# A change to a kernel

A Trainium2 kernel in raw Bass. Each change is traced through the code before it is run; then its result is given, and at the end why.

## The inputs

From the reference program:

~~~python
D_MODEL = 1024
BATCH = 1
SEQ = 512
DEPTH = 1
D_MIX = D_MODEL
HEAD_DIM = 64
GDN_HEADS = (D_MIX // 2) // HEAD_DIM
GDN_WIDTH = GDN_HEADS * HEAD_DIM
CONV_K = 4
CHUNK = 64
SWA_Q_HEADS = (D_MIX // 2) // HEAD_DIM
SWA_KV_HEADS = 2
SWA_GROUP = SWA_Q_HEADS // SWA_KV_HEADS
SWA_Q_WIDTH = SWA_Q_HEADS * HEAD_DIM
SWA_KV_WIDTH = SWA_KV_HEADS * HEAD_DIM
WINDOW = 128
BLOCK = 128
ROPE_THETA = 10000.0
N_GROUPS = 4
EXPERTS_PER_GROUP = 8
N_EXPERTS = N_GROUPS * EXPERTS_PER_GROUP
TOP_K = 2
D_EXPERT = D_MODEL // 4
EPS = 1e-6
IN_WIDTHS = (GDN_WIDTH, GDN_WIDTH, GDN_WIDTH, GDN_WIDTH, GDN_HEADS, GDN_HEADS,
             SWA_Q_WIDTH, SWA_KV_WIDTH, SWA_KV_WIDTH)
IN_WIDTH = sum(IN_WIDTHS)
MIX_OUT_WIDTH = GDN_WIDTH + SWA_Q_WIDTH
HEAD_DIM_2 = 128
HEADS_PER_GROUP = 4
DILATED_GROUPS = ((128, 1), (512, 4), (2048, 16))
N_GROUPS_2 = 3
N_ATTN_HEADS = N_GROUPS_2 * HEADS_PER_GROUP
ATTN_QKV_WIDTH = N_ATTN_HEADS * HEAD_DIM_2
BAND_BLOCK = 128
LRU_WIDTH = D_MODEL
def setup_inputs(seed=0):
    out = dict(first_inputs(seed))
    for name, value in second_inputs(seed + 1).items():
        if name != "x":
            out[name + "_2"] = value
    return out
def setup_inputs(seed=0):
    import zlib
    import numpy as np
    out = dict(_drawn_inputs(seed))
    spreads = {}
    factors = {'q_norm': 5.17,
     'k_norm': 5.405,
     'sinks': 63.76,
     'b_group': 22.529,
     'b_router': 7.832,
     'lru_b_x_2': 8.0,
     'lru_b_a_2': 8.0,
     'ffn2_norm_post_2': 3.785}
    for name, (base, spread) in spreads.items():
        noise = np.random.default_rng([zlib.crc32(name.encode()), seed]).standard_normal(out[name].shape)
        drawn = base * np.exp(spread * noise) if base else spread * noise
        out[name] = __import__('jax').numpy.asarray(drawn.astype(out[name].dtype))
    for name, factor in factors.items():
        out[name] = (out[name] * factor).astype(out[name].dtype)
    return out
~~~

## The kernel

This version passes the check below. Parts that the changes do not touch are left out, as marked.

~~~python
from contextlib import ExitStack
import numpy as np
import concourse.bass as bass
from concourse import mybir
F32 = mybir.dt.float32
F32R = mybir.dt.float32r
I32 = mybir.dt.int32
U32 = mybir.dt.uint32
BF16 = mybir.dt.bfloat16
ALU = mybir.AluOpType
ACT = mybir.ActivationFunctionType
AX_X = mybir.AxisListType.X
P = 128
T = 512
D = 1024
NT = T // P
KD = D // P
# ... lines 18 to 39 left out
def constants():
# ... lines 41 to 60 left out
    parts["before"] = (p < c)
# ... lines 62 to 92 left out
def build(nc, a, const_dram, out):
    ctx = ExitStack()
    with ctx:
# ... lines 96 to 102 left out
        SUCCESSOR = {
            "d_scores": ("w_scores", 16), "d_s_taken": ("w_s_taken", 16), "d_max": ("w_max", 16),
            "d_p": ("w_p", 16), "d_p_turned": ("w_p_turned", 16), "d_pT": ("w_pT_ready", 16),
            "d_values": ("w_values", 16), "d_o_taken": ("w_o_taken", NT), "d_ps0": ("g_turned", 4 * c),
            "d_taken0": ("g_T_even", v), "d_taken1": ("g_T_odd", v), "d_v_taken": ("g_T1", v),
            "d_vT_turned": ("z_taken", 1),
            "mix_high": ("r_gmax", 1), "mix_low": ("r_gexp", 1), "mix_raw0": ("r_M", 1), "mix_raw1": ("r_ranks", 1),
# ... lines 110 to 116 stand in the diff
            "c_diff": ("g_U", v), "c_exp": ("g_Grow", v), "attn_ready": ("g_oroot", 1), "attn_turned": ("w_turned", 1),
            "attnT_ready": ("w_kT", 1), "rec_ready": ("w_qk", 1),
            "m_sigmoids": ("g_roots", 1), "l_mixed": ("g_diff", v), "l_rec": ("g_decay", v),
            "rec_high": ("w_squares", 1),
            "rest_low": ("btab_ones", 1),
# ... lines 122 to 130 left out
        def before(name):
            return SUCCESSOR[name][1] if name in SUCCESSOR else 0
        def S(name):
            if name in SUCCESSOR:
                return S(SUCCESSOR[name][0])
            if name not in sems:
                sems[name] = ctx.enter_context(nc.semaphore(name))
            return sems[name]
        tally = {}
        def nxt(e, name, by=1):
            key = (str(e.engine), name)
            tally[key] = tally.get(key, before(name)) + by
            e.wait_ge(S(name), tally[key])
# ... lines 144 to 167 left out
        HID = NFF * T
# ... lines 169 to 172 left out
        for name, shape in tensors[:-1] + [("hid_high", [P, HID]), ("hid_low", [P, HID]), ("between", [P, HI_AT - 2 * HID]),
                                           ("hT_high", [P, KD * T])]:
            split[name] = typed.enter_context(nc.sbuf_tensor(name + "_split", shape, F32R))
# ... lines 176 to 180 left out
        bank = [ctx.enter_context(nc.psum_tensor(f"bank{i}", [P, 512], F32)) for i in range(8)]
        def region(at, width, pattern=None, base=None, **kw):
            r = (A if base is None else base)[:, at:at + width]
# ... lines 184 to 195 left out
        FIRST = {}
# ... lines 197 to 235 left out
        def load(sp, first, count):
            for i in range(first, first + count):
                if i >= RING:
                    sp.wait_ge(S("slots_used"), i - RING + 1)
# ... lines 240 to 354 left out
        def act_ada2(act, u):
            if u % 2 == 0:
                nxt(act, "ada_ps")
                act.activation(ada_row[0:1, :], bank[7][0:1, 0:256], ACT.Copy).then_inc(S("ada_taken"), 1)
        def pe_ada2_turn(pe, u):
# ... lines 360 to 369 left out
            if u % 2 == 1:
                mm.then_inc(S("slots_used"), 2)
            if u == 15:
                pe.drain().then_inc(S("ada_turned"), 1)
        def dve_ada2_part(dve, u):
# ... lines 375 to 378 left out
            if u % 2 == 0:
                dve.wait_ge(loaded[s % RING], 16 * (s // RING + 1))
                if i >= 2:
                    dve.wait_ge(S("slots_used"), FIRST["ada2"] + 2 * i - 2)
# ... lines 383 to 391 left out
        def act_norm(act, junk, scale, shift, mod_first=False):
            for t in range(NT):
                act.activation(junk, X[:, t, :], ACT.Square, accum_out=ss[:, t:t + 1])
                act.drain()
                act.activation(rstd[:, t:t + 1], ss[:, t:t + 1], ACT.Sqrt, bias=eps, scale=1.0 / D)\
# ... lines 397 to 399 left out
            for k in range(0, KD, 2):
                nxt(act, "x_turned", 2 if k else 1)
                i = act.activation(hT[:, k, :], bank[k][:, :], ACT.Identity, bias=shift[:, k:k + 1],
                                   scale=scale[:, k:k + 1])
            tally[(str(act.engine), "x_turned")] += 1
            i.then_inc(S("hT_even"), 1)
        def dve_xn(dve, xn):
            for t in range(NT):
                nxt(dve, "rms_ready")
                dve.reciprocal(ss[:, t:t + 1], rstd[:, t:t + 1])
                dve.drain()
                dve.tensor_scalar(xn[:, t, :], X[:, t, :], ss[:, t:t + 1], None, ALU.mult).then_inc(S("xn_ready"), 1)
        def dve_norm(dve, xn, scale, shift):
            dve_xn(dve, xn)
            dve_scale(dve, scale, shift)
        def dve_scale(dve, scale, shift):
            for k in range(1, KD, 2):
                nxt(dve, "x_turned", 2)
                i = dve.tensor_scalar(hT[:, k, :], bank[k][:, :], scale[:, k:k + 1], shift[:, k:k + 1],
                                      ALU.mult, ALU.add)
            i.then_inc(S("hT_odd"), 1)
        def pe_turn(pe, src, ready):
            nxt(pe, *ready)
            for t in range(NT):
                if t and ready[0] == "xn_ready":
                    nxt(pe, *ready)
# ... lines 426 to 457 left out
        def pe_gemm_t(pe, s, nk, rhs, banks, ready, free=None):
# ... lines 459 to 461 left out
            for j in range(n // P):
                if free is not None:
# ... lines 464 to 467 left out
                if j < n // P - 1:
                    mm.then_inc(S(ready), 1)
            return mm
        def pe_gemm_n(pe, s, lhs, banks):
            for half in range(2):
# ... lines 473 to 478 left out
                mm.then_inc(S("slots_used"), 1)
        def tokens(k, t):
            return hT[:, k, t * P:(t + 1) * P]
        def pe_proj1(pe):
# ... lines 483 to 496 left out
            mm.then_inc(S("slots_used"), 1)
            for i in range(NM // 2):
# ... lines 499 to 509 left out
                mm.then_inc(S("slots_used"), 1)
# ... lines 511 to 515 left out
        def act_proj1(act):
# ... lines 517 to 522 left out
            for m in range(NM):
# ... lines 524 to 526 left out
                else:
                    act.wait_ge(S("slots_used"), FIRST["qkv"] + i + 1)
                if m >= 2:
                    nxt(act, "conv_done")
                act.activation(convin[:, j, 3:3 + T], bank[j][:, :], ACT.Copy).then_inc(S("conv_in"), 1)
                if m >= 2:
                    act.activation(convT[:, m - 2, :], convacc[:, j, :], ACT.Silu).then_inc(S("silu_done"), 1)
                if m == 2:
                    nxt(act, "w_ss")
                    act.activation(w_r, w_ss, ACT.Sqrt, bias=eps, scale=1.0 / HD).then_inc(S("w_roots"), 1)
# ... lines 537 to 540 left out
                if m == 4:
                    nxt(act, "g_abs")
                    act.activation(g_e, g_s, ACT.Exp, scale=-1.0).then_inc(S("g_exp"), 1)
# ... lines 544 to 561 left out
        def dve_proj1(dve):
            dve.memset(convin[:, :, 0:3], 0.0)
            dve.wait_ge(S("slots_used"), FIRST["sq"] + 2)
# ... lines 565 to 570 left out
            dve.wait_ge(S("slots_used"), FIRST["skv"] + 1)
# ... lines 572 to 574 left out
            for m in range(NM):
# ... lines 576 to 580 left out
                if m == 2:
                    nxt(dve, "w_roots")
                    dve.reciprocal(w_ss, w_r).then_inc(S("w_recip"), 1)
# ... lines 584 to 591 left out
        def dve_z(dve):
            dve.wait_ge(S("slots_used"), FIRST["z"] + 2)
# ... lines 594 to 1013 left out
        def pe_out_gdn(pe, t, c):
            rc = slice(64 * c, 64 * c + 64)
            pe.wait_ge(S("g_vnew"), 2 * t + c + 1)
# ... lines 1017 to 1025 left out
            mm.then_inc(S("g_out"), 1)
        def pe_w_gdn(pe, u):
            t, g = u // 2, u % 2
            r = slice(64 * g, 64 * g + 64)
            if g == 0:
                if t:
                    pe.wait_ge(S("g_o_taken"), 2 * t)
# ... lines 1033 to 1042 left out
        def pe_gdn(pe):
            for s in range(N_STEP):
# ... lines 1045 to 1087 left out
                for u in units(s, L0, L0 + 4):
                    lv = phase(u, s) - L0
                    pe.wait_ge(S("g_Ml"), XAT[u, lv])
                    if lv:
                        pe.wait_ge(S("g_Tm"), TM_AT[u, lv] + before("g_Tm"))
# ... lines 1093 to 1105 left out
            pe.wait_ge(S("g_o_taken"), N_UNIT)
        def act_gdn(act):
            for s in range(N_STEP):
                b = b_step(s)
                if b is not None:
                    t, c = b[0], b[1] // 2
                    rc = slice(64 * c, 64 * c + 64)
                    if b[1] % 2 == 0:
                        act.wait_ge(S("g_v"), 2 * t + c + 1)
                        act.activation(vnew[rc, c, :], bank[6][rc, :], ACT.Copy).then_inc(S("g_vnew"), 1)
                    else:
                        act.wait_ge(S("g_out"), 2 * t + c + 1)
                        act.activation(mixed[rc, t, 0:512], bank[7][rc, :], ACT.Copy).then_inc(S("g_o_taken"), 1)
# ... lines 1119 to 1127 left out
                for u in units(s, L0 + 1, L0 + 4):
                    act.wait_ge(S("g_Tt"), TM_AT[u, phase(u, s) - L0] + before("g_Tt"))
                    act.activation(flat(Tm[u % 2]), bank_a(u)[:, :], ACT.Copy).then_inc(S("g_Tm"), 1)
                for u in units(s, TURN, GROW):
                    p, t = phase(u, s), u // 2
                    if p < GROW and u % 2 == 0:
# ... lines 1134 to 1136 left out
                        act.activation(flat((kT, qT)[p]), bank_a(u)[:, :], ACT.Copy).then_inc(S("g_T_even"), 1)
                    if p == GROW:
                        act.wait_ge(S("g_diff"), u + 1)
                        act.activation(DT[u % 2], DT[u % 2], ACT.Exp).then_inc(S("g_decay"), 1)
                for u in units(s, L0, L0 + 4):
# ... lines 1142 to 1145 left out
                    act.activation(flat(Xs[u % 2]), bank_a(u)[:, :], ACT.Copy).then_inc(S("g_Xs"), 1)
# ... lines 1147 to 1164 left out
        def dve_gdn(dve):
            for s in range(N_STEP):
                b = b_step(s)
                if b is not None and b[1] % 2 == 1:
                    t, c = b[0], b[1] // 2
                    dve.wait_ge(S("g_out"), 2 * t + c + 1)
# ... lines 1171 to 1181 left out
                if w is not None and w % 2 == 0:
                    t = w // 2
                    dve.wait_ge(S("g_turned"), TURN_AT[t, "qg"])
                    if t:
                        dve.wait_ge(S("g_out"), 2 * t)
                    dve.tensor_copy(flat(qgT), bank[6][:, :]).then_inc(S("g_T_odd"), 1)
                for u in units(s, TURN, X1):
# ... lines 1189 to 1201 left out
                    if p == KQ:
# ... lines 1203 to 1216 left out
                        dve.tensor_tensor(tt, four(ident), ml, ALU.subtract).then_inc(S("g_T1"), 1)
                    if p == X1:
                        dve.wait_ge(S("g_kq"), u + 1)
                        if t >= 2:
                            dve.wait_ge(S("g_out"), 2 * t - 2)
# ... lines 1222 to 1226 left out
                        dve.tensor_tensor(Tm[u % 2], four(ident), bank_b(u)[:, :].rearrange("p (j c) -> p j c", c=P),
                                          ALU.subtract).then_inc(S("g_T"), 1)
# ... lines 1229 to 1234 left out
        def act_gdn_end(act):
            act.drain()
            act.activation(squares[:, :, 0:512], mixed[:, :, 0:512], ACT.Square).then_inc(S("g_osq"), 1)
# ... lines 1238 to 1284 left out
        def pe_down(pe, name, n_slots_, lhs):
            for i in range(n_slots_):
# ... lines 1287 to 1295 left out
                mm.then_inc(S("slots_used"), 1)
        def dve_out1(dve):
            dve.wait_ge(S("slots_used"), FIRST["w_out"] + 4)
# ... lines 1299 to 1439 left out
        def act_route(act):
# ... lines 1441 to 1446 left out
            act.activation(r_w2, r_m2, ACT.Exp).then_inc(S("r_wexp"), 1)
            act_h2(act, 3)
            act_h2(act, 0)
            for k in range(KD):
                nxt(act, "m_x_ps", 2 if k else 1)
                act.activation(m_xT[:, k, 0:512], bank[2 * k % 8][:, :], ACT.Copy).then_inc(S("m_x_even"), 1)
            nxt(act, "m_x_ps")
            for n in range(0, 8, 2):
                s = (2 + n) % 8
                nxt(act, "r_C_turned", 2 if n else 1)
                act.activation(m_GT[:, s, :], bank[s][:, :], ACT.Copy).then_inc(S("r_CT_even"), 1)
# ... lines 1458 to 1467 left out
        def dve_route(dve):
# ... lines 1469 to 1493 left out
            dve.tensor_tensor(r_m2, r_m2, r_m1, ALU.subtract).then_inc(S("r_diff"), 1)
# ... lines 1495 to 1541 left out
            dve.tensor_tensor(r_wl, r_w, r_wh.bitcast(F32), ALU.subtract).then_inc(S("w_split"), 1)
# ... lines 1543 to 1578 left out
        def sp_moe_first(sp):
            sp.wait_ge(S("slots_used"), MOE_AT)
# ... lines 1581 to 1725 left out
        def sp_more(sp):
            nxt(sp, "h2_ready", NT)
            def body(n):
# ... lines 1729 to 1732 left out
                sp.wait_ge(S("w_row_ps"), 2 + before("w_row_ps"))
# ... lines 1734 to 1795 left out
        def act_moe_end(act):
            for half in range(2):
                for s in range(8):
                    nxt(act, "m_y_turned")
                    act.activation(y_high[:, s, 512 * half:512 * half + 512], bank[s % 4][:, :], ACT.Copy)\
                       .then_inc(S("y_high"), 1)
        def dve_moe_end(dve):
# ... lines 1803 to 1808 left out
            for half in range(2):
                for s in range(8):
                    nxt(dve, "y_high")
                    dve.tensor_tensor(y_low[half][s], bank[s % 4][:, :],
                                      y_high[:, s, 512 * half:512 * half + 512].bitcast(F32), ALU.subtract)\
# ... lines 1814 to 1846 left out
        def raw(n):
            return ring[:, n % 3, :]
        def high(n):
            return split["ring"][:, 3 + n % 3, :]
        def low(n):
            return split["ring"][:, n % 3, :]
        def sp_ffn(sp, tag):
            f = FIRST[tag]
            wg, wu = a[f"{tag}_w_gate_2"][0], a[f"{tag}_w_up_2"][0]
            def load_slot(n, it, src):
                sp.dma_start(raw(n).rearrange("p (k n) -> p k n", n=src.shape[-1]),
                             src.rearrange("(k p) n -> p k n", p=P)).then_inc(S(f"{tag}_raw{n % 3}"), 16)
            for jj in range(3):
                sp.wait_ge(S("slots_used"), f if tag == "ffn1" else f + jj - 2)
                load_slot(jj, 0, (wg, wu)[jj % 2][:, 256 * (jj // 2):256 * (jj // 2) + 256])
            for jj in range(3, 6):
                sp.wait_ge(S("slots_used"), f + jj - 2)
                load_slot(jj, 0, (wg, wu)[jj % 2][:, 256 * (jj // 2):256 * (jj // 2) + 256])
            with sp.Fori(1, ROUNDS) as it:
                for jj in range(6):
                    sp.wait_ge(S("slots_used"), 6 * it + (f + jj - 2))
                    load_slot(jj, it, (wg, wu)[jj % 2][:, bass.ds(768 * it + 256 * (jj // 2), 256)])
            for n in range(6 * ROUNDS, F_SLOTS):
                sp.wait_ge(S("slots_used"), f + n - 2)
# ... lines 1871 to 1875 left out
        def act_high(act, tag, n, it=0):
            act.wait_ge(S(f"{tag}_raw{n % 3}"), 32 * it + (16 * (n // 3 + 1) + before(f"{tag}_raw{n % 3}")))
            act.activation(high(n), raw(n), ACT.Copy).then_inc(S(f"{tag}_high"), 1)
        def pool_ffn(pool, tag):
            def one(n, it=0):
                pool.wait_ge(S(f"{tag}_high"), 6 * it + n + 1 + before(f"{tag}_high"))
                pool.tensor_tensor(low(n), raw(n), high(n).bitcast(F32), ALU.subtract)\
# ... lines 1883 to 1888 left out
        def pool_low(pool, tag, n):
            pool.wait_ge(S(f"{tag}_high"), n + 1 + before(f"{tag}_high"))
            pool.tensor_tensor(low(n), raw(n), high(n).bitcast(F32), ALU.subtract).then_inc(S(f"{tag}_low"), 1)
        def three(pe, dst, left, right, start, stop):
            for n, (l, r) in enumerate(((0, 0), (0, 1), (1, 0))):
                mm = pe.matmul(dst, left[l], right[r], start=start and n == 0, stop=stop and n == 2)
            return mm
        def pe_ffn(pe, tag):
            f = FIRST[tag]
            def parts(n, cols):
                return [x.rearrange("p (k n) -> p k n", n=cols) for x in (high(n), low(n))]
            def pair(pp, it):
                for which in range(2):
                    n = 2 * pp + which
                    pe.wait_ge(S(f"{tag}_low"), 6 * it + (n + 1) + before(f"{tag}_low"))
                    w = parts(n, 256)
                    for j in range(2):
                        if which == 0:
                            pe.wait_ge(S(f"{tag}_free"), 6 * it + (2 * pp + j + 1) + before(f"{tag}_free"))
# ... lines 1908 to 1911 left out
                        if j == 1:
                            mm.then_inc(S("slots_used"), 1)
# ... lines 1914 to 1920 left out
            pe.wait_ge(S(f"{tag}_free"), NFF + 3 + before(f"{tag}_free"))
            def down(i):
                n = 2 * NPAIRS + i
                pe.wait_ge(S(f"{tag}_low"), n + 1 + before(f"{tag}_low"))
# ... lines 1925 to 1930 left out
            for i in range(NPAIRS - 2):
# ... lines 1932 to 1936 left out
                mm.then_inc(S("slots_used"), 1)
            w = [down(NPAIRS - 2), down(NPAIRS - 1)]
            for t in range(NT):
# ... lines 1940 to 1945 left out
                else:
                    mm.then_inc(S("slots_used"), 2)
# ... lines 1948 to 1955 left out
        def act_ffn(act, tag):
            f = FIRST[tag]
            def unit(u, it):
                if u % 2 == 0:
                    act.wait_ge(S(f"{tag}_gu"), 3 * it + (u // 2 + 1) + before(f"{tag}_gu"))
                else:
                    act.wait_ge(S("slots_used"), 6 * it + (f + u + 1))
                act.wait_ge(S(f"{tag}_free"), 6 * it + (u + 2) + before(f"{tag}_free"))
# ... lines 1964 to 1977 left out
        def dve_ffn(dve, tag):
            dve.drain().then_inc(S(f"{tag}_free"), 3)
            def unit(u, it):
                dve.wait_ge(S(f"{tag}_sg"), 6 * it + (u + 1) + before(f"{tag}_sg"))
# ... lines 1982 to 1987 left out
                dve.tensor_tensor(at[1], hid, at[0].bitcast(F32), ALU.subtract).then_inc(S(f"{tag}_free"), 1)
# ... lines 1989 to 1994 left out
        def act_rows_in(act, post_name, pre_name, after=None):
            if after is not None:
                act.wait_ge(S("slots_used"), after)
            for dst, name in ((post, post_name), (pre, pre_name)):
                if name is not None:
                    act.dma_start(dst, a[name][0:1, :].broadcast_to([P, D])).then_inc(S("post_loaded"), 16)
# ... lines 2001 to 2004 left out
        def act_post(act, t, last):
            if t < NT - 1:
                nxt(act, "tile_done")
            else:
                act.wait_ge(S("slots_used"), last)
# ... lines 2010 to 2014 left out
            act.activation(f_r[:, 1, t:t + 1], f_r[:, 0, t:t + 1], ACT.Sqrt, bias=eps, scale=1.0 / D)\
               .then_inc(S("f_root"), 1)
        def act_rms(act, t):
            act.activation(junkf, X[:, t, :].rearrange("p (k n) -> p k n", k=KD), ACT.Square, accum_out=ss[:, t:t + 1])
            act.drain()
            act.activation(rstd[:, t:t + 1], ss[:, t:t + 1], ACT.Sqrt, bias=eps, scale=1.0 / D).then_inc(S("rms_ready"), 1)
        def act_xT(act, t, at=ALL_BANKS):
            nxt(act, "x_turned")
            for half in range(2):
                i = act.activation(split_at(hT_hi, t, half), turned_of(t, half, at), ACT.Copy)
# ... lines 2025 to 2045 left out
        def dve_post_scale(dve, t):
# ... lines 2047 to 2053 left out
            dve.reciprocal(f_r[:, 0, t:t + 1], f_r[:, 1, t:t + 1])
# ... lines 2055 to 2057 left out
        def dve_unit(dve, t):
            nxt(dve, "rms_ready")
            dve.reciprocal(ss[:, t:t + 1], rstd[:, t:t + 1])
# ... lines 2061 to 2064 left out
        def dve_xT(dve, t, at=ALL_BANKS):
            nxt(dve, "xT_high")
            for half in range(2):
                i = dve.tensor_tensor(split_at(hT_lo, t, half), turned_of(t, half, at),
                                      split_at(hT_hi, t, half).bitcast(F32), ALU.subtract)
# ... lines 2070 to 2141 left out
        MIX = FIRST["q0"]
        N_MIX = FIRST["ffn2"] - MIX
        XR, GL0, LRU, ATTN, GL1, YR, REC_W, OUT2 = (FIRST[n] - MIX for n in ("xr", "gl0", "lru", "attn", "gl1", "yr", "rec", "w_out2"))
        SPLIT = [n for n in range(N_MIX) if not LRU <= n < GL1]
        QKV_SLOTS = XR
        def sp_mix(sp):
            for n in range(N_MIX):
                sp.wait_ge(S("slots_used"), MIX + n - 2)
                src = SLOTS[MIX + n]
                cols = src.shape[-1]
                sp.dma_start(raw(n)[:, 0:src.shape[1] * cols].rearrange("p (k n) -> p k n", n=cols), src)\
                  .then_inc(S(f"mix_raw{n % 3}"), 16)
        def mix_high(act, n):
            if n in SPLIT:
                act_high(act, "mix", n)
        def mix_low(pool, n):
            pool.wait_ge(S("mix_high"), SPLIT.index(n) + 1 + before("mix_high"))
            pool.tensor_tensor(low(n), raw(n), high(n).bitcast(F32), ALU.subtract).then_inc(S("mix_low"), 1)
        def mix_parts(pe, n):
            pe.wait_ge(S("mix_low"), SPLIT.index(n) + 1 + before("mix_low"))
            return [x.rearrange("p (k n) -> p k n", n=256) for x in (high(n), low(n))]
        def mix_raw(pe, n):
# ... lines 2164 to 2178 stand in the diff
            else:
                e.wait_ge(S("slots_used"), MIX + n + 1)
        def unphased(x, dil):
            return x.rearrange("p (d l) -> p l d", d=dil)
        def qkv_place(n, j):
            g, name, i = n // 6, n % 6 // 2, n % 2
            dst = (d_q[g], d_k[g], d_vT)[name]
            return unphased(dst[:, 2 * i + j, :], DILATIONS[g]), DILATIONS[g]
# ... lines 2187 to 2229 left out
        def pe_step(pe, step):
# ... lines 2231 to 2237 left out
            for do, lag in ((pe_scores, 0), (pe_p_turn, 1), (pe_values, 2)):
                u = at_step(step - lag)
                if u is not None:
# ... lines 2241 to 2243 left out
        def pe_mix(pe):
            nxt(pe, "hT_low", NT)
            for n in range(GL0):
                w = mix_parts(pe, n)
                for j in range(2):
                    pe_half(pe, n, j, w, hT_hi, hT_lo)
                    pe_step(pe, 2 * n + j)
            for n in range(GL0, LRU):
                w = mix_parts(pe, n)
                for j in range(2):
                    pe_half(pe, n, j, w, hT_hi, hT_lo)
            pe_combine(pe)
            pe_lru(pe)
            pe_attn(pe)
            for n in range(GL1, REC_W):
                w = mix_parts(pe, n)
                for j in range(2):
# ... lines 2261 to 2270 stand in the diff
            nxt(act, "d_max")
            for n, h in enumerate(hs):
                p = Pd[:, u % 2, n * w:(n + 1) * w]
                act.activation(p, p, ACT.Exp, bias=d_nmx[:, 4 * u + n:4 * u + n + 1],
                               accum_out=record(u)[:, 516 + h:517 + h])
            act.drain().then_inc(S("d_p"), 1)
        def turned_copy(act, u):
# ... lines 2278 to 2282 left out
            act.activation(PdT[:, u % 2, 0:n], bank[4 + u % 2][:, 0:n], ACT.Copy)
            act.drain().then_inc(S("d_pT"), 1)
        def act_step(act, step):
            u = at_step(step - 1)
            if u is not None:
                turned_copy(act, u)
            u = at_step(step)
            if u is not None:
                exps(act, u)
        def act_mix(act):
            mix_high(act, 1)
            act_coefficients(act)
            for n in range(GL0):
                mix_high(act, n + 2)
                for j in range(2):
                    if n < XR:
                        if j == 0:
                            if n == XR - 2:
                                for i in range(4):
                                    act.wait_ge(S(f"rec_stored{i}"), 16 + before(f"rec_stored{i}"))
                            half_ready(act, n, 0)
                            place_, dil = qkv_place(n, 0)
                            act.activation(place_, bank[0][:, :].rearrange("p (l d) -> p l d", d=dil), ACT.Copy)\
                               .then_inc(S("d_taken0"), 1)
                    else:
                        m = 2 * (n - XR) + j
                        half_ready(act, n, j)
                        if m >= 2:
                            act.wait_ge(S("l_conv"), m - 1 + before("l_conv"))
                        act.activation(l_in[:, j, 3:3 + T], bank[j][:, :], ACT.Copy).then_inc(S(f"d_taken{j}"), 1)
                    act_step(act, 2 * n + j)
            for n in range(GL0, LRU):
                mix_high(act, n + 2)
# ... lines 2316 to 2321 left out
            for n in range(GL1 - 2, GL1):
                mix_high(act, n + 2)
            act_roots(act)
            for n in range(GL1, YR):
                mix_high(act, n + 2)
                for j in range(2):
                    act_gate(act, n, j, g_b(2 * (n - GL1) + j))
            for n in range(YR, REC_W):
                mix_high(act, n + 2)
                for j in range(2):
                    m = 2 * (n - YR) + j
# ... lines 2333 to 2352 stand in the diff
        def dve_values(dve, g):
            nxt(dve, "d_vT_turned")
            for t in range(NT):
                i = dve.tensor_copy(d_v[g][:, t, :], bank[2 + t][:, :])
            i.then_inc(S("d_v_taken"), 1)
        def dve_scores(dve, u):
# ... lines 2359 to 2369 left out
            if g == 2:
                dve.wait_ge(S(f"rec_stored{i}"), 16 + before(f"rec_stored{i}"))
# ... lines 2372 to 2380 left out
        def dve_step(dve, step):
# ... lines 2382 to 2384 left out
            if u is not None:
                dve_scores(dve, u)
            u = at_step(step - 2)
            if u is not None:
                dve_outputs(dve, u)
        def dve_conv(dve, m):
            j = m % 2
            if j == 0:
                dve.wait_ge(S("d_taken0"), SPLIT.index(XR + m // 2) + 1 + before("d_taken0"))
            else:
                dve.wait_ge(S("d_taken1"), SPLIT.index(XR + m // 2) + 1 + before("d_taken1"))
            dve.tensor_scalar(l_xc[:, m, :], l_in[:, j, 3:3 + T], col2("conv_w_2", 24 + m),
                              col2("conv_b_2", m), ALU.mult, ALU.add)
            for tap in range(3):
                dve.drain()
                dve.scalar_tensor_tensor(l_xc[:, m, :], l_in[:, j, tap:tap + T], col2("conv_w_2", 8 * tap + m),
                                         l_xc[:, m, :], ALU.mult, ALU.add)
            dve.drain().then_inc(S("l_conv"), 1)
        def dve_mix(dve):
            for n in range(GL0):
                for j in range(2):
# ... lines 2406 to 2408 left out
                    if n < XR and j == 1:
                        if n == XR - 2:
                            for i in range(4):
                                dve.wait_ge(S(f"rec_stored{i}"), 16 + before(f"rec_stored{i}"))
# ... lines 2413 to 2421 left out
            for n in range(REC_W, OUT2):
                for j in range(2):
                    m = 2 * (n - REC_W) + j
                    half_ready(dve, n, j)
                    dve.tensor_tensor(g_b(m), g_b(m), bank[j][:, :], ALU.mult).then_inc(S(f"d_taken{j}"), 1)
                    dve.drain()
                    dve.tensor_tensor(g_a[:, m, :], g_a[:, m, :], g_b(m), ALU.add)
                dve.drain().then_inc(S("m_merged"), 1)
# ... lines 2430 to 2435 stand in the diff
                i = dve.tensor_tensor(merged_lo[:, m, :], merged[:, m, :], merged_hi[m].bitcast(F32), ALU.subtract)
# ... lines 2437 to 2443 stand in the diff
                    if u is None or DUNITS[u][0] == 0:
                        continue
                    g, i, hs, k0, w = DUNITS[u]
                    pool.wait_ge(S("d_o_taken"), u + 1 + before("d_o_taken"))
                    pool.wait_ge(S("d_p"), u + 1 + before("d_p"))
# ... lines 2449 to 2455 left out
                    if i == 3:
                        for b in range(4):
                            pool.wait_ge(S(f"rec_stored{b}"), (16 if g == 1 else 80) + before(f"rec_stored{b}"))
# ... lines 2459 to 2466 left out
        def dve_combine(dve):
# ... lines 2468 to 2474 left out
            for g in range(3):
                dve.tensor_tensor(c_e[g], mx[g], c_m, ALU.subtract)
# ... lines 2477 to 2485 left out
            dve.reciprocal(c_m, c_s)
# ... lines 2487 to 2499 left out
        def act_combine(act):
            nxt(act, "c_diff")
            for g in range(3):
                act.activation(c_e[g], c_e[g], ACT.Exp)
            act.drain().then_inc(S("c_exp"), 1)
        def act_attn(act):
            nxt(act, "attn_turned")
            for k in range(4):
                act.activation(attnT2[:, k, :], bank[4 + k][:, :], ACT.Copy)
# ... lines 2509 to 2515 left out
        l_xc = region(6144, 4096, "p (m t) -> p m t", t=T)
        l_in = region(10240, 1040, "p (b t) -> p b t", b=2)
        l_gx, l_t = (region(14368 + 4096 * i, 4096, "p (m t) -> p m t", t=T) for i in range(2))
        l_q, l_gy = l_xc, l_gx
        g_a = region(0, 4096, "p (m t) -> p m t", t=T)
        merged = g_a
        merged_hi = [region(18464 - HID + 512 * m, T, base=split["hid_low"]) for m in range(7)]
        merged_hi.append(region(10240, T, base=split["hid_high"]))
        merged_lo = region(0, 4096, "p (m t) -> p m t", base=split["hid_high"], t=T)
        rec_hi = region(14368 - HID, 4096, "p (m t) -> p m t", base=split["hid_low"], t=T)
# ... lines 2526 to 2531 stand in the diff
            return region((4096 if m < 4 else 12288) + 512 * (m % 4), T)
        def col2(name, i):
            at, _ = col(name, VEC2)
            return cols2[:, at + i:at + i + 1]
        A_BANKS = (6, 7, 2, 3, 4, 5)
        def pe_lru(pe):
            nxt(pe, "attnT_ready")
            w_lru = [mix_raw(pe, LRU + which) for which in range(2)]
            pe.wait_ge(S("l_conv"), KD + before("l_conv"))
            for m in range(KD):
                h, j = m // 2, m % 2
                if m >= 2:
                    nxt(pe, "l_gates")
                for which in range(2):
                    w = w_lru[which]
                    for i in range(2):
                        mm = pe.matmul(bank[2 + 2 * j + which][:, :], w[:, 2 * h + i, j * P:(j + 1) * P],
                                       l_xc[:, 2 * h + i, :], start=(i == 0), stop=(i == 1))
                    if which == 0 and m == KD - 1:
                        mm.then_inc(S("slots_used"), 1)
                if m < KD - 1:
                    mm.then_inc(S("l_gate_ps"), 1)
                else:
                    mm.then_inc(S("slots_used"), 1)
        def pe_attn(pe):
            for i in range(4):
                w = mix_raw(pe, ATTN + i)
                for j in range(2):
                    m = 2 * i + j
                    if m in (2, 4):
                        nxt(pe, "l_gates")
# ... lines 2563 to 2567 left out
                    if j == 0:
                        mm.then_inc(S("m_attn_ps"), 1)
                    else:
                        mm.then_inc(S("slots_used"), 1)
        def act_lru(act):
            nxt(act, "l_c")
            for m in range(KD):
                j = m % 2
                if m < KD - 1:
                    nxt(act, "l_gate_ps")
                else:
                    act.wait_ge(S("slots_used"), MIX + LRU + 2)
# ... lines 2580 to 2590 stand in the diff
            act.activation(l_e, l_z, ACT.Exp, scale=-1.0).then_inc(S("l_exp"), 1)
        def dve_coefficients(dve):
            at, _ = col("lru_a_param_2", VEC2)
            ap_ = cols2[:, at:at + 8]
            dve.scalar_tensor_tensor(l_z, ap_, -1.0, ap_, ALU.mult, ALU.max).then_inc(S("l_abs"), 1)
            nxt(dve, "l_exp")
            dve_log1p(dve, l_e, l_z, l_p, l_s)
            dve.tensor_scalar(l_z, ap_, -1.0, 0.0, ALU.mult, ALU.max)
            dve.drain()
# ... lines 2600 to 2605 stand in the diff
                if m % 2 == 0:
                    nxt(dve, "m_attn_ps")
                else:
                    dve.wait_ge(S("slots_used"), MIX + ATTN + m // 2 + 1)
# ... lines 2610 to 2633 stand in the diff
            for m in range(KD):
                if m % 2 == 0:
# ... lines 2636 to 2653 stand in the diff
                k = 2 * i + kk_
                c, r = slice(t * P, (t + 1) * P), slice(512 * half, 512 * half + 512)
                return three(pe, bank[2 * t + half][:, :], (merged_hi[k][:, c], merged_lo[:, k, c]),
                             [x[:, kk_, r] for x in w], k == 0, k == KD - 1)
            for i in range(2):
# ... lines 2659 to 2663 left out
                mm.then_inc(S("slots_used"), 1)
            w = [down(i) for i in (2, 3)]
            for t in range(NT):
# ... lines 2667 to 2672 left out
                else:
                    mm.then_inc(S("slots_used"), 2)
                if t >= 2:
                    pe_xT(pe, t - 2)
        def sp_out(sp):
# ... lines 2678 to 2681 left out
            sp.wait_ge(S("out_stored"), 16 * NT + before("out_stored"))
# ... lines 2683 to 2850 left out
~~~

## The check

Each version is built for the chip and then run in the instruction-level simulator with its race detector on. The run must end, and the outputs must be finite and agree with the reference within bounds. A version can fail by a data race, a semaphore race, a deadlock, NaN or inf, wrong values, a read of memory that it has not written, or a refusal by the build. The simulator fills memory that was never written with NaN and refuses most reads of bytes that still belong to an earlier tile.

## Change 1, to the kernel above

~~~diff
--- before.py
+++ after.py
@@ -110,7 +110,7 @@
             "mix_raw2": ("r_diff", 1), "x_new": ("mixed_ready", 1),
             "l_abs": ("g_abs", 1), "l_exp": ("g_exp", 1), "l_c": ("g_ss", 1), "l_scan": ("g_X", 10 * c),
             "l_conv": ("g_Xs", 10 * c), "m_attn": ("g_w", v), "l_gate_ps": ("g_nw", v), "l_gates": ("g_v", v),
-            "l_tanh": ("g_vnew", v), "l_floor": ("g_out", v), "l_sqrt": ("g_o_taken", v), "m_attn_ps": ("g_osq", 1),
+            "l_tanh": ("g_vnew", v), "last_low": ("g_out", v), "l_sqrt": ("g_o_taken", v), "m_attn_ps": ("g_osq", 1),
             "l_gelu": ("g_oss", 1), "ffn1_free": ("g_Ml", 10 * c), "ffn1_gu": ("g_T", 12 * c),
             "ffn1_sg": ("g_Y", 10 * c), "ffn2_free": ("g_state", v), "ffn2_gu": ("g_kk", v), "ffn2_sg": ("g_kq", v),
             "f_squares": ("w_ss", 1), "f_ss": ("w_roots", 1), "f_root": ("angles", 1), "post_loaded": ("rotation", 1),
@@ -2164,15 +2164,17 @@
             pe.wait_ge(S(f"mix_raw{n % 3}"), 16 * (n // 3 + 1) + before(f"mix_raw{n % 3}"))
             cols = SLOTS[MIX + n].shape[-1]
             return raw(n)[:, 0:SLOTS[MIX + n].shape[1] * cols].rearrange("p (k n) -> p k n", n=cols)
-        def pe_split_t(pe, dst, w, j, hi, lo):
+        def pe_split_t(pe, dst, w, j, hi, lo, ready=None):
             for k in range(KD):
+                if ready is not None:
+                    nxt(pe, ready)
                 mm = three(pe, dst[:, :], [x[:, k, j * P:(j + 1) * P] for x in w], (hi[:, k, :], lo[:, k, :]),
                            k == 0, k == KD - 1)
             return mm
-        def pe_half(pe, n, j, w, hi, lo):
+        def pe_half(pe, n, j, w, hi, lo, ready=None):
             if n:
                 nxt(pe, f"d_taken{j}")
-            pe_split_t(pe, bank[j], w, j, hi, lo).then_inc(S("d_ps0" if j == 0 else "slots_used"), 1)
+            pe_split_t(pe, bank[j], w, j, hi, lo, ready).then_inc(S("d_ps0" if j == 0 else "slots_used"), 1)
         def half_ready(e, n, j):
             if j == 0:
                 e.wait_ge(S("d_ps0"), SPLIT.index(n) + 1 + before("d_ps0"))
@@ -2261,10 +2263,8 @@
                     pe_half(pe, n, j, w, hT_hi, hT_lo)
             for n in range(REC_W, OUT2):
                 w = mix_parts(pe, n)
-                if n == REC_W:
-                    nxt(pe, "rec_ready")
                 for j in range(2):
-                    pe_half(pe, n, j, w, rec_hi, rec_lo)
+                    pe_half(pe, n, j, w, rec_hi, rec_lo, "rec_ready" if (n, j) == (REC_W, 0) else None)
             pe_out2(pe)
         def exps(act, u):
             g, i, hs, k0, w = DUNITS[u]
@@ -2333,20 +2333,16 @@
                     half_ready(act, n, j)
                     nxt(act, "l_scan")
                     act.activation(l_gy[:, m, :], bank[j][:, :], ACT.Gelu_apprx_tanh).then_inc(S(f"d_taken{j}"), 1)
-            for m in range(KD):
-                nxt(act, "l_rec")
-                act.activation(rec_hi[:, m, :], l_r(m), ACT.Copy).then_inc(S("rec_high"), 1)
-                if m == 0:
-                    mix_high(act, REC_W + 2)
-            mix_high(act, REC_W + 3)
+                    nxt(act, "l_rec")
+                    act.activation(rec_hi[:, m, :], l_r(m), ACT.Copy).then_inc(S("rec_high"), 1)
             for n in range(4):
-                if n < 3:
-                    mix_high(act, OUT2 + n)
+                mix_high(act, REC_W + 2 + n)
                 nxt(act, "m_merged")
                 for m in (2 * n, 2 * n + 1):
                     i = act.activation(merged_hi[m], merged[:, m, :], ACT.Copy)
                 i.then_inc(S("m_high"), 1)
-            mix_high(act, OUT2 + 3)
+            for n in (2, 3):
+                mix_high(act, OUT2 + n)
         def act_gate(act, n, j, dst):
             half_ready(act, n, j)
             act.activation(dst, bank[j][:, :], ACT.Sigmoid).then_inc(S(f"d_taken{j}"), 1)
@@ -2430,6 +2426,9 @@
                 if n > REC_W:
                     dve_merged(dve, n - REC_W - 1)
             dve_merged(dve, 3)
+            n = N_MIX - 1
+            dve.wait_ge(S("mix_high"), SPLIT.index(n) + 1 + before("mix_high"))
+            dve.tensor_tensor(low(n), raw(n), high(n).bitcast(F32), ALU.subtract).then_inc(S("last_low"), 1)
         def dve_merged(dve, n):
             nxt(dve, "m_high")
             for m in (2 * n, 2 * n + 1):
@@ -2437,7 +2436,7 @@
             i.then_inc(S("m_low"), 1)
         def pool_mix(pool):
             for n in range(N_MIX):
-                if n in SPLIT:
+                if n in SPLIT and n < N_MIX - 1:
                     mix_low(pool, n)
                 for step in (2 * n - 4, 2 * n - 3):
                     u = at_step(step - 2) if step >= 2 else None
@@ -2526,6 +2525,7 @@
         rec_lo = region(6144, 4096, "p (m t) -> p m t", base=split["hid_high"], t=T)
         l_c = region(29856, 8)
         l_e, l_z, l_p, l_s = (region(29864 + 8 * i, 8) for i in range(4))
+        l_a = l_e
         def l_r(m):
             return region((22560 if m < 4 else 10240) + 512 * (m % 4), T)
         def g_b(m):
@@ -2580,11 +2580,14 @@
                 act.activation(l_gx[:, m, :], bank[2 + 2 * j][:, :], ACT.Sigmoid, bias=col2("lru_b_x_2", m))
                 act.activation(l_t[:, m, :], bank[3 + 2 * j][:, :], ACT.Sigmoid, bias=col2("lru_b_a_2", m))
                 act.drain().then_inc(S("l_gates"), 1)
-                act.activation(l_t[:, m, :], l_t[:, m, :], ACT.Tanh, scale=l_c[:, m:m + 1])
-            act.drain().then_inc(S("l_tanh"), 1)
+            for m in range(KD):
+                act.activation(l_r(m), l_t[:, m, :], ACT.Exp, scale=l_a[:, m:m + 1])
+            act.drain()
+            for m in range(KD):
+                act.activation(l_t[:, m, :], l_t[:, m, :], ACT.Tanh, scale=l_c[:, m:m + 1]).then_inc(S("l_tanh"), 1)
         def act_roots(act):
-            nxt(act, "l_mixed")
             for m in range(KD):
+                nxt(act, "l_mixed")
                 act.activation(l_q[:, m, :], l_t[:, m, :], ACT.Sqrt).then_inc(S("l_sqrt"), 1)
         def act_coefficients(act):
             nxt(act, "l_abs")
@@ -2600,6 +2603,7 @@
             dve.tensor_tensor(l_s, l_z, l_s, ALU.add)
             dve.drain()
             dve.tensor_scalar(l_c, l_s, 4.0, None, ALU.mult)
+            dve.tensor_scalar(l_a, l_s, -8.0, None, ALU.mult)
             dve.drain().then_inc(S("l_c"), 1)
         def dve_attn(dve, ms):
             for m in ms:
@@ -2610,24 +2614,21 @@
                 dve.tensor_tensor(g_a[:, m, :], g_a[:, m, :], bank[A_BANKS[m % 6]][:, :], ALU.mult)\
                    .then_inc(S("m_attn"), 1)
         def dve_lru(dve):
-            nxt(dve, "l_tanh")
-            dve.tensor_scalar(l_t, l_t, 1.0e-30, None, ALU.max)
-            dve.tensor_tensor(l_gx, l_gx, l_xc, ALU.mult)
-            dve.drain().then_inc(S("l_mixed"), 1)
             for m in range(KD):
-                dve.tensor_scalar(l_r(m), l_t[:, m, :], -1.0, -1.0, ALU.mult, ALU.add)
+                dve.wait_ge(S("l_gates"), m + 1 + before("l_gates"))
+                dve.tensor_tensor(l_gx[:, m, :], l_gx[:, m, :], l_xc[:, m, :], ALU.mult)
+            dve.drain()
+            for m in range(KD):
+                nxt(dve, "l_tanh")
+                dve.tensor_scalar(l_t[:, m, :], l_t[:, m, :], 1.0e-30, None, ALU.max).then_inc(S("l_mixed"), 1)
             dve_attn(dve, (0, 1))
             for m in range(KD):
-                dve.drain()
-                dve.reciprocal(l_r(m), l_r(m))
-                dve.drain()
                 nxt(dve, "l_sqrt")
-                dve.scalar_tensor_tensor(l_t[:, m, :], l_t[:, m, :], -1.0, l_r(m), ALU.add, ALU.mult)
-                dve.scalar_tensor_tensor(l_q[:, m, :], l_r(m), -2.0, l_q[:, m, :], ALU.mult, ALU.mult)
+                dve.scalar_tensor_tensor(l_q[:, m, :], l_r(m), 1.0, l_q[:, m, :], ALU.add, ALU.mult)
                 dve.drain()
                 dve.tensor_tensor(l_q[:, m, :], l_q[:, m, :], l_gx[:, m, :], ALU.mult)
                 dve.drain().then_inc(S("l_scan"), 1)
-                dve.tensor_tensor_scan(l_r(m), l_t[:, m, :], l_q[:, m, :], 0.0, ALU.mult, ALU.add)
+                dve.tensor_tensor_scan(l_t[:, m, :], l_r(m), l_q[:, m, :], 0.0, ALU.mult, ALU.add)
                 if m < 3:
                     dve_attn(dve, (2 * m + 2, 2 * m + 3))
             dve.drain()
@@ -2636,18 +2637,21 @@
                     dve.wait_ge(S("d_taken0"), SPLIT.index(YR + m // 2) + 1 + before("d_taken0"))
                 else:
                     dve.wait_ge(S("d_taken1"), SPLIT.index(YR + m // 2) + 1 + before("d_taken1"))
-                dve.tensor_tensor(l_r(m), l_r(m), l_gy[:, m, :], ALU.mult).then_inc(S("l_rec"), 1)
-            for m in range(KD):
+                dve.tensor_tensor(l_r(m), l_t[:, m, :], l_gy[:, m, :], ALU.mult).then_inc(S("l_rec"), 1)
+                dve.drain()
                 nxt(dve, "rec_high")
-                dve.tensor_tensor(rec_lo[:, m, :], l_r(m), rec_hi[:, m, :].bitcast(F32), ALU.subtract)
-            dve.drain().then_inc(S("rec_ready"), 1)
+                dve.tensor_tensor(rec_lo[:, m, :], l_r(m), rec_hi[:, m, :].bitcast(F32), ALU.subtract)\
+                   .then_inc(S("rec_ready"), 1)
         def pe_out2(pe):
             nxt(pe, "d_taken0")
             nxt(pe, "d_taken1")
             nxt(pe, "m_attn", KD - 2)
             def down(i):
                 n = OUT2 + i
-                pe.wait_ge(S("mix_low"), SPLIT.index(n) + 1 + before("mix_low"))
+                if i < 3:
+                    pe.wait_ge(S("mix_low"), SPLIT.index(n) + 1 + before("mix_low"))
+                else:
+                    nxt(pe, "last_low")
                 nxt(pe, "m_low")
                 return [x.rearrange("p (k n) -> p k n", n=D) for x in (high(n), low(n))]
             def add(w, i, kk_, t, half):
~~~

### Trace

1. Hunks in order.
- SUCCESSOR: `l_floor` becomes `last_low`, on `g_out` from count v.
- `pe_split_t` and `pe_half` gain `ready`. PE takes `rec_ready` once per k, only in half (REC_W, 0).
- `act_mix`: the `l_rec` wait and `rec_hi` copy move into the YR loop, and the `mix_high` calls are redistributed.
- `dve_mix` computes the low part of slot N_MIX-1 and increments `last_low`. Pool skips that slot.
- `l_a = l_e`, 8 columns at 29864.
- `act_lru`: Exp into `l_r`, drain, then Tanh with one `l_tanh` increment per m. `act_roots` takes `l_mixed` per m.
- `dve_coefficients` writes `l_a`.
- `dve_lru` has new algebra: the scan writes `l_t`, and `rec_ready` is incremented per m.
- `pe_out2`: slot 3 waits for `last_low`.

2. Algebra. Let s be `l_s` and r the gate. The old code has t = tanh(4sr), `l_r` = -1/(1+t), a = (t-1)*`l_r` = (1-t)/(1+t) = exp(-8sr), and q = 2*sqrt(t)/(1+t). The new code has `l_a` = -8s, so Exp gives the same a. Since 1+a = 2/(1+t), `(l_r + 1.0) * l_q` is the same q. The scan is a*state + q*gx in both. The 1e-30 floor now touches only the sqrt input. The values agree, and an underflowing a goes to 0, which is finite. Exp is a looser table than tanh (budget 400 ULP), a relative error of a few 1e-5 at most, which should stay small in a decaying scan.

3. Is `l_a` written safely over `l_e`? DVE's log1p reads `l_e` earlier, and a `dve.drain()` stands before the `l_c` instruction. The `l_c` and `l_a` instructions both only read `l_s` and write different columns. The following drain increments `l_c`, and ACT does `nxt(act, "l_c")` before its gates. Whether another mix buffer covers 29864..29871 between the coefficients and the LRU is in lines left out. Printed regions do not.

4. `l_r(m)` is now written by ACT, earlier than DVE wrote it. For m=4..7 the bytes are columns 10240..12287. `l_in` occupies 10240..11279 and is read by `dve_conv`. PE waits for `l_conv` at KD before any gate matmul, and ACT waits on PE, so those reads are over. `g_b(4)` begins at 12288, so there is no overlap. For m=0..3 the bytes are 22560..24607, and `l_t` ends at 22560. Attention buffers might have lived there. PE enters `pe_lru` only after `attnT_ready`, which follows the combine. The old DVE write followed `l_tanh`, while `pe_attn` could still be reading `attnT2`, so any overlap with that would have been exposed before too. Layouts of the older buffers are left out.

5. ACT hazards. Every sigmoid pair is drained with `l_gates`. Exp m reads `l_t` and writes `l_r`; `act.drain()` follows all eight; then Tanh overwrites `l_t`. DVE reads `l_r` only after taking `l_tanh`, which comes after that drain.

6. DVE front of `dve_lru`. It waits for `l_gates` at v+1 .. v+8, increments made only by ACT's ordered drains. `l_gx[m] *= l_xc[m]` then runs on complete data. A drain follows, and only then comes the first `l_mixed`. This matters because `l_q` is `l_xc` and ACT's Sqrt m=0 overwrites it; all eight products are finished by then. PE's reads of `l_xc` ended before ACT's last `slots_used` wait. `l_tanh`: eight increments, eight takes. `l_mixed`: eight and eight, each carried by the writing instruction.

7. Scan. For m=0: `l_sqrt` is taken, `l_q` formed, drain, times `l_gx`, drain with `l_scan`, then the scan writes `l_t[0]`. ACT's Sqrt read of `l_t[0]` is behind `l_sqrt`. m=7 is the same, followed by a drain before the products. ACT's Gelu m overwrites `l_gx[m]` after `l_scan` m, when its read is drained.

8. YR loop, deadlock? ACT m=0: half ready, `l_scan`, Gelu with `d_taken0`, wait for `l_rec` 1. DVE finishes the scans needing `l_sqrt` 8 (already in `act_roots`) and `dve_attn` (PE's attention slots, earlier on PE), then waits `d_taken0`, increments `l_rec`, drains, waits `rec_high` 1. ACT copies and goes to m=1, Gelu, `d_taken1`. They alternate through m=7 without a cycle.

9. `rec_hi[m]` starts at absolute 14368+512m, the bytes of `l_gy[m]`. DVE's product reading `l_gy[m]` carries `l_rec`, which ACT waits for, and Gelu m+1 writes the next block. `rec_lo[m]` covers `l_q[m]`, dead after the drained scans. `dve.drain()` stands between the `l_r(m)` write and its read in the subtraction.

10. PE `rec_ready`: k=0..7 waits for 2..9 over `before` = 1; DVE supplies eight. Each increment follows DVE's `rec_high` wait, so the high part is covered too. Half j=1 comes after all eight. `start` is only k==0, so waits inside the group change nothing.

11. Slots at the end. YR's last trip splits REC_W+1. Then n=0 splits REC_W+2, whose load needs the YR slots used. n=1 splits REC_W+3, needing REC_W used. n=2 splits OUT2, needing REC_W+1; n=3 splits OUT2+1, needing REC_W+2. `m_merged` 2 (n=1) needs REC_W+1, split before; `m_merged` 3 needs REC_W+2 from n=0; `m_merged` 4 needs REC_W+3 from n=1. `dve_merged(0)` waits for the first `m_high`, given by n=0. No circle. After the loop OUT2+2 needs REC_W+3 used, and OUT2+3 needs OUT2 used, which PE does with low(OUT2) and the first `m_low`.

12. `last_low`. DVE has passed `dve_merged(3)`, so PE holds four `m_low`. DVE waits for the last `mix_high`; ACT had waited for the raw DMA, and SP's load had waited until slot n-3 was used, so low(n) is free. PE's `nxt(pe, "last_low")` waits for v+1. `g_out` is incremented by `pe_out_gdn` once per (t, c). PE no longer waits for `mix_low` on it, so Pool's missing increment strands none of the printed waits; a successor counting `mix_low` could sit in left-out table lines.

13. `merged_hi` 0..6 lie over `l_t[0..6]`, which now holds scan results. ACT writes them after `m_merged`, which follows every DVE product reading `l_t`. `merged_hi[7]` lies on `l_r(4)`, also consumed earlier. Operands are all SBUF, with full partitions and legal engine operations.

14. Weighing. No fault is met in printed lines. Remaining risks are the longer life of `l_a` at 29864, hidden buffers at 22560, and hidden semaphore successors. The riskiest new access is ACT's early write of `l_r(m)`, closed by `pe.wait_ge(S("l_conv"), KD + before("l_conv"))` and `nxt(pe, "attnT_ready")`. The forecast is a pass.

Verdict before the run: it passes the check (chance of passing: 80 in 100).

### Result

The version passed the check. It also gave the right result on a Trainium2 chip.

## Why change 1 passed

A near version failed with a semaphore race:

~~~text
SemaphoreRace: DVE (I-12873) increments semaphore 194:r_gexp from 42 to 43 and is not ordered after PE (I-9120)'s wait for it >= 41, which can be met by Pool (I-13487) (incremented it to 41) and also by this update: on hardware the wait may pass after either.
~~~

From that version to this one:

~~~diff
--- before.py
+++ after.py
@@ -111,5 +111,5 @@
             "l_abs": ("g_abs", 1), "l_exp": ("g_exp", 1), "l_c": ("g_ss", 1), "l_scan": ("g_X", 10 * c),
             "l_conv": ("g_Xs", 10 * c), "m_attn": ("g_w", v), "l_gate_ps": ("g_nw", v), "l_gates": ("g_v", v),
-            "l_tanh": ("g_vnew", v), "l_floor": ("g_out", v), "l_sqrt": ("g_o_taken", v), "m_attn_ps": ("g_osq", 1),
+            "l_tanh": ("g_vnew", v), "last_low": ("g_out", v), "l_sqrt": ("g_o_taken", v), "m_attn_ps": ("g_osq", 1),
             "l_gelu": ("g_oss", 1), "ffn1_free": ("g_Ml", 10 * c), "ffn1_gu": ("g_T", 12 * c),
             "ffn1_sg": ("g_Y", 10 * c), "ffn2_free": ("g_state", v), "ffn2_gu": ("g_kk", v), "ffn2_sg": ("g_kq", v),
@@ -2427,5 +2427,7 @@
                     dve_merged(dve, n - REC_W - 1)
             dve_merged(dve, 3)
-            mix_low(dve, N_MIX - 1)
+            n = N_MIX - 1
+            dve.wait_ge(S("mix_high"), SPLIT.index(n) + 1 + before("mix_high"))
+            dve.tensor_tensor(low(n), raw(n), high(n).bitcast(F32), ALU.subtract).then_inc(S("last_low"), 1)
         def dve_merged(dve, n):
             nxt(dve, "m_high")
@@ -2647,5 +2649,8 @@
             def down(i):
                 n = OUT2 + i
-                pe.wait_ge(S("mix_low"), SPLIT.index(n) + 1 + before("mix_low"))
+                if i < 3:
+                    pe.wait_ge(S("mix_low"), SPLIT.index(n) + 1 + before("mix_low"))
+                else:
+                    nxt(pe, "last_low")
                 nxt(pe, "m_low")
                 return [x.rearrange("p (k n) -> p k n", n=D) for x in (high(n), low(n))]
~~~

The easiest place to break is the last split slot. Its low part now comes from DVE, while Pool still makes all the others.

In the near version `mix_low(dve, N_MIX - 1)` raised the same counter as Pool. `mix_low` is an alias of `r_gexp` with base 1, so 43 is the forty-second split slot, `OUT2 + 3`, and PE's wait for 41 is `OUT2 + 1`. The load of `OUT2 + 3` waits only until PE has used `OUT2`. Nothing therefore orders DVE's increment after PE's wait for 41, or after Pool's increment to 41. With Pool only at 40, DVE's increment could release PE before Pool has written the low part of `OUT2 + 1`. The message names exactly this: Pool's update to 41 and DVE's 42 to 43 can both meet that wait.

Here DVE increments `last_low`, and PE takes slot 3 by `nxt(pe, "last_low")`, so the `mix_low` waits in `down` are met by Pool alone. The semaphore behind `last_low` is `g_out`, whose printed increments are PE's own, all issued before the mix.

The rule behind the message: no second increment that is ordered neither after a wait nor after the increments that the wait counted may be able to meet it. That the early release would give wrong sums on a chip is likely, not run.

The trace in hindsight. Step 12 decided the case. It follows DVE's `dve.wait_ge(S("mix_high"), ...)`, the free slot and PE's wait for v+1, and notes that Pool's missing increment strands no printed wait. It does not state the hazard that the separate name removes, DVE's increment on `mix_low` being able to meet PE's earlier wait in place of Pool's, nor say outright that every `g_out` wait, or every increment it counted, comes before DVE's increment. Steps 3, 4 and 12 leave doubts to left-out lines: the bytes at 29864, the buffers at 22560, and a successor counting `mix_low`. The simulator pass settles them for the checker, and the chip run gave the right result. The outputs stayed within the bounds, which agrees with step 2's expectation that the Exp error stays small, but no run printed here measures that error itself.

To carry over. When one item of a counted series moves to another engine, check whether its increment can meet an earlier wait on the shared semaphore. If nothing orders it after that wait or after the increments that the wait counted, look for a separate semaphore and recount who waits on each.
